# A change to a kernel

A Trainium2 kernel in raw Bass. Each change is traced through the code before it is run; then its result is given, and at the end why.

## The inputs

From the reference program:

~~~python
D_MODEL = 1024
BATCH = 1
SEQ = 512
DEPTH = 2
CHUNK = 64
Q_BLOCK = 128
EPS = 1e-6
MLA_HEADS = 6
MLA_Q_RANK = 256
MLA_KV_RANK = 128
MLA_NOPE = 64
MLA_ROPE = 32
MLA_V = 64
ROPE_THETA = 10000.0
DIFF_HEADS = 6
DIFF_QK = 32
DIFF_V = 2 * DIFF_QK
CH_HEADS = 4
CH_HD = 64
CH_LEFT = 8
CH_BAND = (CH_LEFT + 1) * CHUNK
REL_MAX = 256
N_REL = REL_MAX + CHUNK
MLA_WIDTH = MLA_HEADS * MLA_V
DIFF_WIDTH = DIFF_HEADS * DIFF_V
CH_WIDTH = CH_HEADS * CH_HD
MIX_WIDTH = MLA_WIDTH + DIFF_WIDTH + CH_WIDTH
IN_MLA = MLA_Q_RANK + MLA_KV_RANK + MLA_ROPE
IN_DIFF = 2 * DIFF_HEADS * 2 * DIFF_QK + DIFF_HEADS * DIFF_V
IN_CH = 3 * CH_WIDTH
IN_WIDTH = IN_MLA + IN_DIFF + IN_CH
D_FF = 2816
CONV_W = 3
HEAD_DIM = 64
ROT_DIM = HEAD_DIM // 4
ROPE_THETA_2 = 500000.0
A_Q_HEADS = 8
A_KV_HEADS = 2
A_WINDOW = 128
B_GROUPS = ((128, 1), (512, 4), (2048, 16))
N_B_GROUPS = 3
B_HEADS_PER_GROUP = 4
D_FF_2 = 4 * D_MODEL
PLE_DIM = 256
N_BRANCHES = 2
LN_EPS = 1e-5
B_W = B_HEADS * HEAD_DIM
def setup_inputs(seed=0):
    out = dict(first_inputs(seed))
    for name, value in second_inputs(seed + 1).items():
        if name != "x":
            out[name + "_2"] = value
    return out
def setup_inputs(seed=0):
    import zlib
    import numpy as np
    out = dict(_drawn_inputs(seed))
    spreads = {}
    factors = {'attn_norm': 3.848,
     'mla_q_norm': 8.0,
     'mla_kv_norm': 5.795,
     'diff_norm': 24.944,
     'mla_out_norm': 23.451,
     'chunk_out_norm': 26.044,
     'ffn_norm': 7.211,
     'ffn_conv_b': 6.729,
     'final_norm': 82.061,
     'b_gate_2': 114.825,
     'a_sink_2': 200.0,
     'b_ple_gate_2': 5.865}
    for name, (base, spread) in spreads.items():
        noise = np.random.default_rng([zlib.crc32(name.encode()), seed]).standard_normal(out[name].shape)
        drawn = base * np.exp(spread * noise) if base else spread * noise
        out[name] = __import__('jax').numpy.asarray(drawn.astype(out[name].dtype))
    for name, factor in factors.items():
        out[name] = (out[name] * factor).astype(out[name].dtype)
    return out
~~~

## The kernel

This version passes the check below. Parts that the changes do not touch are left out, as marked.

~~~python
import math
from contextlib import ExitStack
import numpy as np
import concourse.bass as bass
from concourse import mybir
F32 = mybir.dt.float32
F32R = mybir.dt.float32r
I32 = mybir.dt.int32
U8 = mybir.dt.uint8
ALU = mybir.AluOpType
ACT = mybir.ActivationFunctionType
AX = mybir.AxisListType
P = 128
S = 512
NTB = S // P
D = 1024
NC_ = D // P
L = 2
EPS, LN_EPS = 1e-6, 1e-5
NEG = -1e30
UNIT = 1024
RING = 4
MLA_H, MLA_NOPE, MLA_ROPE, MLA_V = 6, 64, 32, 64
MLA_QK = MLA_NOPE + MLA_ROPE
DIFF_H, DIFF_QK, DIFF_V = 6, 32, 64
CH_H, CH_HD, CHUNK, REL_MAX = 4, 64, 64, 256
FF1, FF1_C = 2816, 22
# ... lines 28 to 35 left out
UNITS_1 = 4 + 6 + 4 + 6 + 2 + 1 + 8 + 2 * FF1_C + 8 * len(FF1_GROUPS)
UNITS_2 = 17 + 8 + 24 + 8 + 16 * FF2_GROUPS + 10
N_UNITS = L * (UNITS_1 + UNITS_2)
_COLS = [("attn_norm", 8, L), ("ffn_norm", 8, L), ("q_norm", 2, L), ("kv_norm", 1, L), ("mla_out", 3, L),
         ("diff_norm", 3, L), ("ch_out", 2, L), ("conv", 4 * 44, L), ("final", 8, 1), ("lam", 128, L),
         ("b_gate", 16, L), ("b_ple", 8, L), ("ln1_g", 8, L), ("ln1_b", 8, L), ("ln2_g", 8, L), ("ln2_b", 8, L),
         ("sink", 8, L)]
COL = {}
_at = 0
for _n, _w, _l in _COLS:
    for _i in range(_l):
        COL[_n, _i] = _at
        _at += _w
N_ALL = _at
# ... lines 50 to 57 stand in the diff
    BANK += [_ring[_i % len(_ring)] for _i in range(_n)]
USE = [BANK[:_i].count(BANK[_i]) for _i in range(len(BANK))]
class Seq:
# ... lines 61 to 67 stand in the diff
    at = [k * its // (4 * n_tiles) for k in range(4 * n_tiles)]
    return [at.count(it) for it in range(its)], at[3::4]
class Task:
    def __init__(self, maps, n, kind, scale, vs, base, oc, qb, first, last, **more):
        self.maps, self.n, self.kind, self.scale, self.vs = maps, n, kind, scale, vs
        self.base, self.oc, self.qb, self.first, self.last = base, oc, qb, first, last
        self.more = more
def build(nc, xt, weights, cols, k1, k2, relb, pos_row, pos_col, pt, out):
    ctx = ExitStack()
    with ctx:
        sem = lambda n: ctx.enter_context(nc.semaphore(n))
# ... lines 79 to 92 left out
        hi = [place(f"hi{b}", [P, NC_, S], F32R, buf_at[b]) for b in range(2)]
        lo = [place(f"lo{b}", [P, NC_, S], F32R, buf_at[b] + 8 * KB2) for b in range(2)]
# ... lines 95 to 97 left out
        sq = [place(f"sq{i}", [P, S], F32, take(KB2)) for i in range(4)]
        rx = place("rx", [P, S], F32, take(KB2))
        tmp = [place(f"tmp{i}", [P, S], F32, take(KB2)) for i in range(3)]
# ... lines 101 to 106 left out
        bias = place("bias", [P, CH_H, S], F32, tab_at)
# ... lines 108 to 110 left out
        kc2 = place("kc2", [P, N_K2 + N_ALL - N_COLS], F32, tab_at)
# ... lines 112 to 168 left out
        ohi = O2m("ohi", [P, 6, S], F32R)
        olo = O2m("olo", [P, 6, S], F32R)
# ... lines 171 to 177 left out
        ps = ctx.enter_context(nc.psum_tensor("ps", [P, 8, 512], F32))
        S_BANK, T_BANK, O_BANK = (4, 5, 6), (7, 0), 1
        cv = [ps[:, 4 + i, :] for i in range(2)]
        fv = [ps[:, 6 + i, :] for i in range(2)]
        acc = ps[:, 7, :]
# ... lines 183 to 186 left out
        var = small[:, 80:112].rearrange("p (t w) -> p t w", w=8)
        sdv = small[:, 112:144].rearrange("p (t w) -> p t w", w=8)
        rst = small[:, 144:176].rearrange("p (t w) -> p t w", w=8)
        mb = small[:, 176:224].rearrange("p (g t h) -> p g t h", g=3, t=4)
        db = small[:, 224:272].rearrange("p (g t h) -> p g t h", g=3, t=4)
        lamt = small[:, 272:288]
        rstx = small[:, 288:292]
# ... lines 194 to 199 stand in the diff
                return col[:, c:c + 1]
            c += N_K2 - N_COLS
            return kc2[:, c:c + 1]
        w_loaded = [sem(f"w_loaded{i}") for i in range(RING)]
        w_hi_in = [sem(f"w_hi_in{i}") for i in range(RING)]
        w_split = sem("w_split")
        w_used = sem("w_used")
        part_done = sem("part_done")
        d_free = [sem(f"d_free{i}") for i in range(4)]
# ... lines 209 to 212 left out
        aux_in = sem("aux_in")
        x_ready = sem("x_ready")
        val_ready = sem("val_ready")
        hi_ready = sem("hi_ready")
        lo_ready = sem("lo_ready")
        sq_ready = sem("sq_ready")
# ... lines 219 to 224 stand in the diff
        bc_ready = sem("bc_ready")
        r_ready = sem("r_ready")
        bc_used = sem("bc_used")
        dve_step = sem("dve_step")
# ... lines 229 to 250 left out
        o_done = sem("o_done")
        relu_done = sem("relu_done")
        def tasks_1(b, l):
            ts = []
            for h in range(DIFF_H):
                for qb in range(NTB):
# ... lines 257 to 264 left out
                    ts.append(Task(maps, n, "diff", DIFF_QK ** -0.5, [vd[:, kb, h * 64:h * 64 + 64] for kb in range(qb + 1)],
                                   64 * (h % 2), dq[h // 2], qb, h % 2 == 0 and qb == 0, h % 2 == 1 and qb == NTB - 1,
                                   add=alibi[a][h][:, off:off + n], coef=-slope / DIFF_QK ** -0.5,
                                   alibi=DIFF_H * l + h + 1))
            for h in range(CH_H):
                for qb in range(NTB):
                    n = P * (qb + 1)
                    r = slice(64 * (h % 2), 64 * (h % 2) + 64)
                    ts.append(Task([(cq[b][h // 2][r, qb * P:(qb + 1) * P], ck[b][h // 2][r, 0:n])], n, "norm", CH_HD ** -0.5,
                                   [vc[:, kb, h * 64:h * 64 + 64] for kb in range(qb + 1)],
                                   64 * (h % 2), cq[b][h // 2], qb, h % 2 == 0 and qb == 0, h % 2 == 1 and qb == NTB - 1,
                                   add=bias[:, h, S - n:S]))
            for h in range(MLA_H):
                for qb in range(NTB):
                    n = P * (qb + 1)
                    ts.append(Task([(mq[b][h][0:MLA_QK, qb * P:(qb + 1) * P], mk[b][h][0:MLA_QK, 0:n])], n, "norm", MLA_QK ** -0.5,
                                   [vm[:, kb, h * 64:h * 64 + 64] for kb in range(qb + 1)],
                                   64 * (h % 2), mq[b][h - h % 2], qb, h % 2 == 0 and qb == 0, h % 2 == 1 and qb == NTB - 1,
                                   add=kc1[:, S - n:S]))
            return ts
        def tasks_2(l):
            ts = []
            for h in range(A_QH):
                for qb in range(NTB):
# ... lines 289 to 292 left out
                    ts.append(Task([(aq[h // 2][r, qb * P:(qb + 1) * P], ak[0 if kv == h % 2 else 1][r, k0 * P:k1_ * P])],
                                   n, "sink", HD ** -0.5, [v2[:, kb, kv * 64:kv * 64 + 64] for kb in range(k0, k1_)],
                                   64 * (h % 2), aq[h // 2], qb, h % 2 == 0 and qb == 0, h % 2 == 1 and qb == NTB - 1,
                                   add=kc2[:, K2["wa"] + off:K2["wa"] + off + n], sink=pcol("sink", l, h)))
            for g in range(B_G):
                for h in range(B_HG):
                    for qb in range(NTB):
# ... lines 300 to 306 left out
                        ts.append(Task([(bq[c][r, qb * P:(qb + 1) * P], bk[c][r, k0 * P:k1_ * P])], n, "raw", HD ** -0.5,
                                       [v2[:, kb, vo:vo + 64] for kb in range(k0, k1_)],
                                       64 * (h % 2), bq[c], qb, h % 2 == 0 and qb == 0, h % 2 == 1 and qb == NTB - 1,
                                       add=kc2[:, at:at + n], m=mb[:, g, qb, h:h + 1], d=db[:, g, qb, h:h + 1], g=g,
# ... lines 311 to 321 left out
        in_buf = {l: l % 2 for l in range(L)}
# ... lines 323 to 328 left out
        AT_STATS, AT_SPREAD, AT_Q, AT_K, AT_V, AT_READY = 16, 19, 23, 29, 32, 38
        AT_DIFF, AT_CH, AT_OUT, AT_OUT2, AT_MLA = 41, 45, 48, 50, (52, 59)
        N_ROPE, N_GATE, N_CHAIN = 12, 12, 4
        FILL, FILL_END = pieces(N_ROPE + N_GATE, len(TASKS["2", 0]))
        WBANK = (4, 5, 6, 7, 0, 1)
        block = ctx.enter_context(nc.Block())
        @block.sync
# ... lines 336 to 345 stand in the diff
                    sp.dma_start(raw[s][:, :], weights[i * RING + s]).then_inc(w_loaded[s], 16)
            for c in range(NC_):
                sp.wait_ge(o_done, c + 1)
                sp.dma_start(out[c * P:(c + 1) * P, :], x[:, c, :]).then_inc(out_done, 16)
            sp.wait_ge(out_done, 16 * NC_)
        @block.gpsimd
        def _(pool):
            def load_high(s, i, first=False):
                if not first:
                    pool.wait_ge(w_used, i * RING + (s + 1 - RING))
                pool.dma_start(whi[s][:, :], weights[i * RING + s]).then_inc(w_hi_in[s], 16)
            def low_half(s, i):
                pool.wait_ge(w_loaded[s], i * 16 + 16)
# ... lines 359 to 368 stand in the diff
                for s in range(1, RING):
                    load_high(s, i)
                    low_half(s - 1, i)
            low_half(RING - 1, N_UNITS // RING - 1)
        @block.tensor
        def _(pe):
# ... lines 375 to 381 left out
            def tile(slot, bank, off, step, m, src, kcs, need, wait_unit=None, wait_free=None):
                if wait_unit is not None:
                    pe.wait_ge(w_split, wait_unit)
                if wait_free is not None:
                    pe.wait_ge(d_free[bank], wait_free)
# ... lines 387 to 392 left out
            def dense(n, src, nk, need=None, between=None):
                if need is not None and n > 1:
                    for j in range(2):
                        pe.wait_ge(w_split, q.unit + j + 1)
                        if USE[q.tile + j]:
                            pe.wait_ge(d_free[BANK[q.tile + j]], USE[q.tile + j])
# ... lines 399 to 429 left out
            def spread(bank, src_cols, rows=P):
                for tb in range(NTB):
                    a = src_cols(tb)
                    last = nc.tensor.matmul(ps[:, bank, tb * P:(tb + 1) * P], a, ident, start=True, stop=True)
                return last
            def wide(w):
                return lambda tb: rst[:, tb, w:w + 1].to_broadcast([P, P])
            def sums():
                for tb in range(NTB):
                    last = nc.tensor.matmul(ps[:, 4 + tb, 0:1], rx[:, tb * P:(tb + 1) * P], ones, start=True, stop=True)
                last.then_inc(sum_done, 1)
            def input_norm():
                if q.bca:
                    pe.wait_ge(r_ready, q.bca)
                q.sq += NC_
                pe.wait_ge(sq_used, q.sq)
                sums()
            def input_spread(copied=1):
                pe.wait_ge(rs_ready, q.norm + 1)
                spread(4, wide(0)).then_inc(bc_ready, 1)
                q.norm += 1
                q.bca += copied
# ... lines 452 to 537 left out
            for l in range(L):
                a, b = in_buf[l], 1 - in_buf[l]
                A, B = (hi[a], lo[a]), (hi[b], lo[b])
# ... lines 541 to 551 left out
                M = (mhi, mlo)
                def fill(it):
# ... lines 554 to 585 left out
                    elif AT_V <= it < AT_V + NTB:
                        tb = it - AT_V
# ... lines 588 to 610 left out
                    elif it == AT_CH:
# ... lines 612 to 617 left out
                        last.then_inc(sum_done, 1)
                        q.tile += 1
                    elif it in (AT_OUT, AT_OUT2):
                        if it == AT_OUT:
                            pe.wait_ge(rs_ready, q.norm + 2)
                        for c in ((None, 0), (1, 2))[it == AT_OUT2]:
                            pe.wait_ge(d_free[BANK[q.tile]], USE[q.tile])
# ... lines 625 to 634 left out
                        last.then_inc(bc_ready, 1)
# ... lines 636 to 638 left out
                pe.wait_ge(r_ready, q.bca)
                q.sq += 3
                pe.wait_ge(sq_used, q.sq)
# ... lines 642 to 644 left out
                def mla_factors():
                    pe.wait_ge(rs_ready, q.norm + 1)
                    spread(4, wide(0)).then_inc(bc_ready, 1)
                    q.norm += 1
                dense(8, A, NC_, need, (5, mla_factors))
                need = q.chunk
                q.chunk += NC_
                for i, g in enumerate(FF1_GROUPS):
                    if i == 0:
                        dense(2, B, NC_, need)
                        input_norm()
                        dense(1, B, NC_)
                        input_spread()
                        dense(2 * g - 3, B, NC_)
                    else:
                        dense(2 * g, B, NC_)
# ... lines 661 to 683 stand in the diff
                dense(5, A, NC_, need)
                values(4, 2, 384, A, need, natural)
                values(4, 2, 512, A, need, by4)
                all_read()
                pe.wait_ge(rope_done, L * 7 + 17 * l + 5)
                pe.wait_ge(kcopy, L * 6 + 2 * (l + 1))
                attention(TASKS["2", l], slots_2, lambda it: quarters(FILL[it], A) if it < len(FILL) else None)
                pe.wait_ge(o_free, q.o)
                for k, src in enumerate((mb, db)):
                    for g in range(B_G):
                        bank = WBANK[3 * k + g]
                        for tb in range(NTB):
                            last = nc.tensor.matmul(ps[0:4, bank, tb * P:(tb + 1) * P], src[:, g, tb, :], ident,
# ... lines 697 to 701 left out
                for pair in range(2):
                    for g in range(B_G):
                        bank = WBANK[3 * pair + g]
                        nc.tensor.matmul(ps[:, bank, :], kc2[0:4, K2["sel"] + pair * P:K2["sel"] + (pair + 1) * P],
# ... lines 706 to 709 left out
                for c in range(NC_):
                    tile(q.unit % 4, BANK[q.tile], 0, P, P, M, range(4), None, q.unit + 1, USE[q.tile]).then_inc(part_done, 1)
                    q.tile += 1
                    tile(q.unit % 4, BANK[q.tile], 4 * P, P, P, M, (4, 5), None, q.unit + 1, USE[q.tile]).then_inc(w_used, 1)
                    q.tile += 1
                    q.unit += 1
# ... lines 716 to 722 stand in the diff
                    dense(8, A, NC_, need)
                    fneed = q.chunk
                    q.chunk += 8
                    dense(8, B, NC_, fneed)
                pneed = q.chunk
                q.chunk += 2
                for r in range(2):
                    dense(4, A, NC_)
                    for j in range(4):
                        tile(q.unit % 4, BANK[q.tile], j * P, 4 * P, P, (phi, plo), (0, 1), pneed, q.unit + 1,
# ... lines 733 to 739 stand in the diff
            q = Seq()
            V = nc.vector
            step = [0]
            def link(ins):
                step[0] += 1
                ins.then_inc(dve_step, 1)
# ... lines 746 to 757 left out
            def low(src, dst, i):
                dve.wait_ge(hi_ready, q.chunk + 1)
                V.tensor_tensor(dst[1][:, i, :], src, dst[0][:, i, :].bitcast(F32), ALU.subtract).then_inc(lo_ready, 1)
# ... lines 761 to 772 left out
            def add_square(c, n=NC_):
                q.sq += 1
                dve.wait_ge(sq_ready, q.sq)
                to, so_far = (rx[:, :] if n < NC_ or c == n - 1 else acc), (rx[:, :] if n < NC_ else acc)
                if c == 1:
                    V.tensor_tensor(to, sq[(q.sq - 2) % 4][:, :], sq[(q.sq - 1) % 4][:, :], ALU.add).then_inc(sq_used, 2)
                elif c > 1:
# ... lines 780 to 789 stand in the diff
                for c in range(NC_):
                    dve.wait_ge(hi_ready, q.chunk + 1)
                    V.scalar_tensor_tensor(out=dst[1][:, c, :], in0=x[:, c, :], scalar=gain(c), in1=dst[0][:, c, :].bitcast(F32),
                                           op0=ALU.mult, op1=ALU.subtract).then_inc(lo_ready, 1)
                    q.chunk += 1
                for c in range(NC_):
                    add_square(c)
            def factors(ranges, n_cols, eps, n_chunks, times=None):
                if n_chunks:
                    q.sq += n_chunks
                    dve.wait_ge(sq_used, q.sq)
                else:
                    q.sums += 1
                    dve.wait_ge(sum_done, q.sums)
                for k, (c0, c1, n) in enumerate(ranges):
                    ins = V.tensor_scalar(var[:, :, c0:c1], ps[:, 4:8, c0:c1], 1.0 / n, eps, ALU.mult, ALU.add)
                ins.then_inc(var_ready, 1)
                q.sd += 1
                dve.wait_ge(sd_ready, q.sd)
                if times is None:
                    V.reciprocal(rst[:, :, 0:n_cols], sdv[:, :, 0:n_cols]).then_inc(rs_ready, 1)
                else:
                    link(V.reciprocal(rst[:, :, 0:n_cols], sdv[:, :, 0:n_cols]))
                    V.tensor_scalar(rst[:, :, times[0]:times[1]], rst[:, :, times[0]:times[1]], times[2], None,
                                    ALU.mult).then_inc(rs_ready, 1)
                q.norm += 1
# ... lines 816 to 832 left out
                            V.tensor_tensor_reduce(out=p_ap, in0=s_ap, in1=t.more["add"], scale=-t.scale, scalar=3.0e38,
                                                   op0=ALU.add, op1=ALU.min, accum_out=m_ap).then_inc(s_free, 1)
# ... lines 835 to 837 left out
                                V.scalar_tensor_tensor(out=m_ap, in0=t.more["sink"], scalar=-1.0, in1=m_ap,
                                                       op0=ALU.mult, op1=ALU.min).then_inc(ngm_ready, 1)
# ... lines 840 to 865 left out
            def tables():
                dve.wait_ge(aux_in, 64)
# ... lines 868 to 871 left out
                for qb in range(NTB):
                    off, n = P * (qb * (qb + 1) // 2), P * (qb + 1)
                    V.tensor_scalar(dist[:, off:off + n], posf[:, 0:n], pci[:, qb:qb + 1], None, ALU.subtract).then_inc(tab_ready, 1)
# ... lines 875 to 890 left out
                link(V.tensor_scalar(ang[R, :], ang[R, :], math.pi / 2, None, ALU.add))
                link(V.tensor_scalar(tk[R, :], ang[R, :], math.pi, -2 * math.pi, ALU.is_gt, ALU.mult))
                link(V.tensor_tensor(ang[R, :], ang[R, :], tk[R, :], ALU.add))
                V.tensor_scalar(cos1[R, :], ang[R, :], PI, -PI, ALU.min, ALU.max).then_inc(tab_ready, 1)
                dve.wait_ge(tab_act, 1 + NTB + 2)
                link(V.tensor_scalar(sin1[R, :], sin1[R, :], kc1[R, K1["sign"]:K1["sign"] + 1], None, ALU.mult))
            def rope_96(t):
                if q.rope:
                    dve.wait_ge(rope_done, q.rope)
                q.rope += 1
                link(V.stream_shuffle(tmp[2][R, :], t[R, :], swap16))
# ... lines 902 to 911 stand in the diff
                A, B = (hi[a], lo[a]), (hi[b], lo[b])
                if l:
                    prep(lambda c: pcol("attn_norm", 1, c), A)
                factors([(0, 1, D)], 1, EPS, 0)
                dve.wait_ge(rs_ready, q.norm)
                V.tensor_copy(rstx, rst[:, :, 0]).then_inc(tab_ready, 1)
# ... lines 918 to 920 left out
                link(V.tensor_tensor(tmp[2][:, 0:64].rearrange("p (a d) -> p a d", a=2), lv[:, 0:4:2, :], lv[:, 1:4:2, :], ALU.mult))
                V.reduce_sum(lamt[:, 0:2], tmp[2][:, 0:64].rearrange("p (a d) -> p a d", a=2), axis=AX.X).then_inc(tab_ready, 1)
                q.bca += 1
                dve.wait_ge(r_ready, l * 2 + 1)
# ... lines 925 to 930 left out
                dve.wait_ge(tab_act, NTB + 2 + l + 1)
                link(V.tensor_tensor(lamt[:, 4:5], lamt[:, 3:4], lamt[:, 2:3], ALU.subtract))
                link(V.tensor_scalar(lamt[:, 4:5], lamt[:, 4:5], -li, None, ALU.add))
                dve.wait_ge(aux_in, 64 + 16 * l)
# ... lines 935 to 938 left out
                def side(it):
                    if it - 1 in FULL_END:
# ... lines 941 to 944 left out
                        if i == 4:
                            dve.wait_ge(d_free[BANK[q.tile - 2]], USE[q.tile - 2] + 1)
                            rope_96(kr)
                    elif it == AT_STATS + 1:
                        q.sq += 3
                        dve.wait_ge(sq_used, q.sq)
                        sums = ps[:, BANK[q.tile], 0:8].rearrange("p (t w) -> p t w", w=2)
                        V.tensor_scalar(var[:, :, 0:1], sums[:, :, 0:1], 1.0 / 256, EPS, ALU.mult, ALU.add).then_inc(var_ready, 1)
                        V.tensor_scalar(var[:, :, 1:2], sums[:, :, 1:2], 1.0 / 128, EPS, ALU.mult, ALU.add).then_inc(free(), 1)
# ... lines 954 to 984 left out
                    elif it == AT_CH + 1:
                        q.sums += 1
                        dve.wait_ge(sum_done, q.sums)
                        sums = ps[:, BANK[q.tile], 0:24].rearrange("p (t w) -> p t w", w=6)
                        V.tensor_scalar(var[:, :, 2:8], sums, 1.0 / 64, EPS, ALU.mult, ALU.add).then_inc(free(), 1)
                        sums = ps[:, BANK[q.tile], 0:4].rearrange("p (t w) -> p t w", w=1)
# ... lines 991 to 1013 left out
                dve.wait_ge(bc_ready, q.norm)
# ... lines 1015 to 1023 left out
                dve.wait_ge(r_ready, l * 2 + 2)
                ff = 0
                for g in FF1_GROUPS:
                    for c in range(g):
# ... lines 1028 to 1032 left out
                        for k in range(2):
                            q.aux += 1
                            dve.wait_ge(act_step, q.aux)
                            j = fc + 22 * k
                            link(V.scalar_tensor_tensor(out=cv[k], in0=hb[k][:, 1:S + 1], scalar=cw(1, j), in1=cv[k],
                                                        op0=ALU.mult, op1=ALU.add))
                            V.scalar_tensor_tensor(out=cv[k], in0=hb[k][:, 0:S], scalar=cw(0, j), in1=cv[k],
                                                   op0=ALU.mult, op1=ALU.add).then_inc(tab_ready, 1)
                        q.aux += 1
                        dve.wait_ge(act_step, q.aux)
                        o = fv[q.val % 2]
                        dve.wait_ge(lo_ready, q.chunk - 1)
                        V.tensor_tensor(o, gt[:, :], cv[0], ALU.mult).then_inc(val_ready, 1)
# ... lines 1046 to 1056 stand in the diff
            A, B = (hi[0], lo[0]), (hi[1], lo[1])
# ... lines 1058 to 1081 stand in the diff
                    if i and not last:
                        dve.wait_ge(hi_ready, q.chunk + 1)
# ... lines 1084 to 1089 stand in the diff
                    tile_ready()
                    bank = BANK[q.tile]
                    dve.wait_ge(rope_done, q.rope)
                    q.rope += 1
                    link(V.tensor_tensor(tmp[0][:, :], ps[:, bank, :], sin2, ALU.mult))
                    V.tensor_tensor(tmp[2][:, :], ps[:, bank, :], cos2, ALU.mult).then_inc(free(), 1)
                    link(V.stream_shuffle(tmp[1][:, :], tmp[0][:, :], swap8))
                    to, a_, b_ = dst[:, :], tmp[2][:, :], tmp[1][:, :]
                    if r > 1:
                        to = to.rearrange("p (r i) -> p i r", r=r)
                        a_, b_ = (v.rearrange("p (i r) -> p i r", r=r) for v in (a_, b_))
                    V.tensor_tensor(to, a_, b_, ALU.add).then_inc(rope_done, 1)
# ... lines 1102 to 1118 left out
                for g in range(B_G):
                    V.tensor_tensor(m_[g][H4, :], m_[g][H4, :], rowt[H4, :], ALU.subtract).then_inc(wexp_in, 1)
# ... lines 1121 to 1152 left out
                for c in range(NC_):
                    tile_ready()
                    V.scalar_tensor_tensor(out=x[:, c, :], in0=x[:, c, :], scalar=ALPHA, in1=ps[:, BANK[q.tile], :],
                                           op0=ALU.mult, op1=ALU.add).then_inc(free(), 1)
                    dve.wait_ge(d_free[BANK[q.tile - 1]], USE[q.tile - 1] + 1)
                    add_x(c)
                layer_norm(l, 1, False)
                for g in range(FF2_GROUPS):
                    for c in range(8):
# ... lines 1162 to 1166 left out
                        dve.wait_ge(d_free[bank], USE[q.tile - 1] + 1)
                        low(o, B, c)
                    for c in range(NC_):
                        tile_ready()
                        V.scalar_tensor_tensor(out=x[:, c, :], in0=x[:, c, :], scalar=ALPHA if g == 0 else 1.0,
                                               in1=ps[:, BANK[q.tile], :], op0=ALU.mult, op1=ALU.add).then_inc(free(), 1)
                dve.wait_ge(aux_in, 64 + 16 * (L + 1) + 16 * l)
                for c in range(2):
                    low(praw[:, c, :], (phi, plo), c)
                for r in range(2):
                    q.tile += 4
                    q.unit += 4
                    for j in range(4):
                        dve.wait_ge(d_free[BANK[q.tile - 4]], USE[q.tile - 4] + 1)
                        tile_ready(last=(j == 3))
                        bank = BANK[q.tile]
                        dve.wait_ge(x_ready, q.x)
                        V.tensor_tensor(cv[0], sq[j][:, :], ps[:, bank, :], ALU.mult).then_inc(free(), 1)
                        dve.wait_ge(d_free[bank], USE[q.tile - 1] + 1)
                        V.tensor_tensor(x[:, 4 * r + j, :], x[:, 4 * r + j, :], cv[0], ALU.add).then_inc(x_ready, 1)
                        q.x += 1
                        dve.wait_ge(x_ready, q.x)
                        add_x(4 * r + j)
                layer_norm(l, 2, l == L - 1)
        @block.scalar
        def _(act):
            q = Seq()
            A_ = nc.scalar.activation
            act.dma_start(kc1[:, :], k1).then_inc(par_in, 16)
            act.dma_start(col[:, 0:N_COLS // 2], cols[:, 0:N_COLS // 2]).then_inc(par_in, 16)
# ... lines 1197 to 1204 stand in the diff
                where = where or (lambda i, k: tmp[k % 2][:, :])
                for i in range(n):
                    q.val += 1
                    act.wait_ge(val_ready, q.val)
                    high(where(i, q.val - 1), dst, at + i)
            def square(src):
                if q.sq >= 4:
                    act.wait_ge(sq_used, q.sq - 3)
                A_(sq[q.sq % 4][:, :], src, ACT.Square).then_inc(sq_ready, 1)
                q.sq += 1
            def x_written(c):
                t = q.tile - NC_ + c
                act.wait_ge(d_free[BANK[t]], USE[t] + 1)
            def prep(gain, dst, ready=True):
                for c in range(NC_):
# ... lines 1220 to 1223 left out
                    A_(dst[0][:, c, :], x[:, c, :], ACT.Copy, scale=gain(c)).then_inc(hi_ready, 1)
                for c in range(NC_):
                    square(x[:, c, :])
            def root(n_cols):
# ... lines 1228 to 1233 stand in the diff
                    q.unit += 1
                else:
                    act.wait_ge(part_done, q.part + 1)
                    q.part += 1
            def free():
                b = d_free[BANK[q.tile]]
                q.tile += 1
                return b
            def take_values(dst, n_units, n, at, scale=None):
                q.unit += n_units
                act.wait_ge(w_used, q.unit)
                for tb in range(NTB):
                    kw = {"scale": rstx[:, tb:tb + 1]} if scale else {}
                    A_(dst[:, tb, at:at + n], ps[:, 4 + tb, 0:n], ACT.Copy, **kw).then_inc(v_free, 1)
            def attention(ts, slots, side=None):
                n = len(ts)
                for it in range(n + 3):
                    if it < n:
                        t, pb = ts[it], slots(it)[0]
                        for m in range(len(t.maps)):
                            s = q.s
                            act.wait_ge(s_free, s + 1)
                            if t.kind == "sink":
                                q.sink += 1
                                act.wait_ge(ngm_ready, q.sink)
# ... lines 1259 to 1263 left out
                    if 0 <= it - 2 < n:
# ... lines 1265 to 1268 left out
                        A_(slots(it - 2)[1][t.id % 2][:, 0:t.n], ps[:, T_BANK[t.id % 2], 0:t.n], ACT.Copy).then_inc(pt_ready, 1)
                    if 0 <= it - 3 < n and ts[it - 3].last:
                        t = ts[it - 3]
                        act.wait_ge(pv_done, t.id + 1)
                        src = ps[:, O_BANK, :]
                        g = t.more.get("g", 0)
                        if g:
                            r = B_RES[g]
                            A_(t.oc[:, :].rearrange("p (i r) -> p r i", r=r), src.rearrange("p (r i) -> p r i", r=r),
                               ACT.Copy).then_inc(o_free, 1)
                        else:
                            A_(t.oc[:, :], src, ACT.Copy).then_inc(o_free, 1)
                        q.o += 1
                    if side:
# ... lines 1283 to 1288 stand in the diff
            for l in range(L):
                a, b = in_buf[l], 1 - in_buf[l]
                A, B = (hi[a], lo[a]), (hi[b], lo[b])
                if l:
                    prep(lambda c: pcol("attn_norm", 1, c), A)
                root(1)
                q.norm += 1
                act.wait_ge(bc_ready, q.norm)
                A_(rx[:, :], ps[:, 4, :], ACT.Copy).then_inc(r_ready, 1)
                tabs += 2
                act.wait_ge(tab_ready, tabs)
                A_(lamt[:, 2:4], lamt[:, 0:2], ACT.Exp).then_inc(tab_act, 1)
                if l == 0:
                    for qb in range(NTB):
# ... lines 1303 to 1305 left out
                        A_(dist[:, off:off + n], dist[:, off:off + n], ACT.Abs).then_inc(tab_act, 1)
                    tabs += 1
                    act.wait_ge(tab_ready, tabs)
                    A_(sin1[R, :], sin1[R, :], ACT.Sin).then_inc(tab_act, 1)
                    A_(cos1[R, :], cos1[R, :], ACT.Sin).then_inc(tab_act, 1)
# ... lines 1311 to 1316 left out
                def slope_times_distance(h):
                    A_(alibi[a][h][:, :], dist[:, :], ACT.Copy,
                       scale=TASKS["1", l][NTB * h].more["coef"]).then_inc(alibi_ready, 1)
                def side(it):
                    if it % 4 == 2 and it < 4 * DIFF_H - 4:
                        slope_times_distance(it // 4 + 1)
                    if it == FULL_END[2] + 2:
                        for i in range(3):
                            act.wait_ge(d_free[BANK[q.tile + i]], USE[q.tile + i] + 1)
                            square(cc[i][:, :])
                        q.tile += 8
                    elif it == AT_STATS + 1:
                        act.wait_ge(d_free[BANK[q.tile]], USE[q.tile] + 1)
# ... lines 1330 to 1349 left out
                    elif AT_V + 1 <= it < AT_V + 1 + NTB:
                        tb = it - AT_V - 1
# ... lines 1352 to 1379 left out
                if l + 1 < L:
                    act.dma_start(bias[:, :, :], relb[l + 1]).then_inc(aux_in, 16)
                else:
                    act.dma_start(kc2[:, :], k2).then_inc(aux_in, 16)
                act.wait_ge(o_free, q.o)
                square(mq[b][4][:, :])
                for b_ in (2, 3):
                    act.wait_ge(d_free[b_], q.freed(b_))
# ... lines 1388 to 1398 left out
                act.wait_ge(bc_ready, q.norm)
                A_(rx[:, :], ps[:, 4, :], ACT.Copy).then_inc(r_ready, 1)
                ff = 0
                for g in FF1_GROUPS:
                    for c in range(g):
                        fc = ff + c
                        for k in range(2):
                            j = fc + 22 * k
                            act.wait_ge(d_free[BANK[q.tile]], USE[q.tile] + 1)
                            q.tile += 1
                            q.unit += 1
                            A_(cv[k], hb[k][:, 2:S + 2], ACT.Identity, bias=pcol("conv", l, 3 * 44 + j),
                               scale=pcol("conv", l, 2 * 44 + j)).then_inc(act_step, 1)
                        tabs += 2
                        act.wait_ge(tab_ready, tabs)
                        A_(gt[:, :], cv[1], ACT.Silu).then_inc(act_step, 1)
                        split_high(1, A, c, where=lambda i, k: fv[k % 2])
                    ff += g
                    q.tile += 8
                    q.unit += 8
# ... lines 1419 to 1425 stand in the diff
            def layer_norm(l, which, last):
                b_ = f"ln{which}_b"
                for c in range(NC_):
# ... lines 1429 to 1444 stand in the diff
                act.wait_ge(rope_done, 7 * L + 17 * l + 5)
                A_(ak[1][0:64, :], ak[0][64:128, :], ACT.Copy).then_inc(kcopy, 1)
                A_(ak[1][64:128, :], ak[0][0:64, :], ACT.Copy).then_inc(kcopy, 1)
                take_values(v2, 4, 384, 0)
# ... lines 1449 to 1451 left out
                def gate(j):
                    tile_ready()
                    A_(gate_s[j][:, :], ps[:, BANK[q.tile], :], ACT.Identity,
                       bias=pcol("b_gate", l, 8 * (j % 2) + j // 2)).then_inc(free(), 1)
# ... lines 1456 to 1460 left out
                for k in range(2):
                    for g in range(B_G):
                        act.wait_ge(row_done, 6 * l + 3 * k + g + 1)
                        dst, src = bk[3 * k + g][0:4, :], ps[0:4, WBANK[3 * k + g], :]
                        r = B_RES[g]
                        if g:
                            dst, src = dst.rearrange("p (i r) -> p r i", r=r), src.rearrange("p (r i) -> p r i", r=r)
                        A_(dst, src, ACT.Copy).then_inc(row_ready, 1)
# ... lines 1469 to 1471 left out
                for g in range(B_G):
                    act.wait_ge(wexp_in, 3 * l + g + 1)
                    A_(bk[g][0:4, :], bk[g][0:4, :], ACT.Exp, scale=-1.0).then_inc(wexp, 1)
# ... lines 1475 to 1480 left out
                for b in (2, 3):
                    act.wait_ge(d_free[b], q.freed(b))
                for c in range(NC_):
                    for k in range(2):
                        gs = gate_s[2 * c + k]
                        A_(gs[:, :], gs[:, :], ACT.Sigmoid).then_inc(gate_ready, 1)
# ... lines 1487 to 1517 left out
def weight_stream(a):
# ... lines 1519 to 1531 left out
    def wide(w, k):
        for r in range(0, w.shape[0], k * P):
            unit(w[r:r + k * P])
# ... lines 1535 to 1597 left out
def constants():
# ... lines 1599 to 1610 left out
    k2 = np.zeros((P, N_K2), np.float32)
    c3 = np.arange(384)[None] - P
    k2[:, K2["wa"]:K2["wa"] + 384] = np.where(abs(p - c3) > 128, NEG, 0.0)
    k2[:, K2["w0"]:K2["w0"] + 384] = np.where(abs(p - c3) > 64, NEG, 0.0)
    c1 = np.arange(P)[None]
    k2[:, K2["w1"]:K2["w1"] + P] = np.where(abs(p - c1) > 64, NEG, 0.0)
    k2[:, K2["w2"]:K2["w2"] + P] = np.where((p - c1) % (B_DIL[2] // B_RES[2]) != 0, NEG, 0.0)
    inv = np.float32(500000.0) ** (-np.arange(0, 16, 2, dtype=np.float32) / np.float32(16))
    ang = (np.arange(S, dtype=np.float32)[:, None] * inv[None]).astype(np.float32)
    cos, sin = np.cos(ang.astype(np.float64)).T, np.sin(ang.astype(np.float64)).T
    k2[:, K2["cos"]:K2["cos"] + S] = 1
# ... lines 1622 to 1627 stand in the diff
            k2[2 * pair + h, at:at + 64] = 1
    return k1, k2
def kernel(**inputs):
    import concourse.bacc as bacc
    from concourse.bass_utils import run_bass_kernel_spmd
    a = {k: np.asarray(v) for k, v in inputs.items()}
    k1, k2 = constants()
# ... lines 1635 to 1653 left out
~~~

## The check

Each version is built for the chip and then run in the instruction-level simulator with its race detector on. The run must end, and the outputs must be finite and agree with the reference within bounds. A version can fail by a data race, a semaphore race, a deadlock, NaN or inf, wrong values, a read of memory that it has not written, or a refusal by the build. The simulator fills memory that was never written with NaN and refuses most reads of bytes that still belong to an earlier tile.

## Change 1, to the kernel above

~~~diff
--- before.py
+++ after.py
@@ -50,8 +50,8 @@
 N_COLS = COL["b_gate", 0]
 K1 = dict(mask=0, ident=512, halves=640, ones=642, inv=643, sign=644)
 N_K1 = 645
-K2 = dict(wa=0, w0=384, w1=768, w2=896, cos=1024, sin=1536, sel=2048)
-N_K2 = 2304
+K2 = dict(wa=0, w0=384, w1=768, w2=896, cos=1024, sin=1536, sel=2048, avg=2304, eps=2432)
+N_K2 = 2434
 BANK = []
 for _n, _ring in ([(6, (0, 1, 2, 3)), (30, (2, 3)), (8 + 2 * FF1_C + 8 * len(FF1_GROUPS), (0, 1, 2, 3))] * L
                   + [(5, (0, 1, 2, 3)), (12 + 2 * NC_, (2, 3)), (2 * NC_ + 8 + 16 * FF2_GROUPS + 16, (0, 1, 2, 3))] * L):
@@ -61,7 +61,7 @@
     def __init__(self):
         self.unit = self.tile = self.part = self.vgrp = self.chunk = self.val = self.sq = self.norm = 0
         self.s = self.task = self.o = self.x = self.rope = self.kcopy = self.bca = self.bcd = self.mu = 0
-        self.sink = self.sd = self.var = self.sums = self.aux = self.quarter = 0
+        self.sink = self.root = self.mean = self.back = self.sd = self.var = self.sums = self.aux = self.quarter = 0
     def freed(self, bank):
         return BANK[:self.tile].count(bank)
 def pieces(n_tiles, its):
@@ -194,6 +194,9 @@
         ident = kc1[:, K1["ident"]:K1["ident"] + P]
         ones = kc1[:, K1["ones"]:K1["ones"] + 1]
         halves = kc1[:, K1["halves"]:K1["halves"] + 2]
+        avg = kc2[:, K2["avg"]:K2["avg"] + P]
+        eps_of = lambda k: kc2[0:1, K2["eps"] + k:K2["eps"] + k + 1]
+        root_row = tmp[2][0:1, :]
         def pcol(name, layer, j):
             c = COL[name, layer] + j
             if c < N_COLS:
@@ -219,6 +222,9 @@
         sq_used = sem("sq_used")
         sum_done = sem("sum_done")
         x_summed = sem("x_summed")
+        mean_ready = sem("mean_ready")
+        row_rooted = sem("row_rooted")
+        x_back = sem("x_back")
         var_ready = sem("var_ready")
         sd_ready = sem("sd_ready")
         rs_ready = sem("rs_ready")
@@ -336,10 +342,15 @@
         def _(sp):
             def first_unit(s):
                 sp.dma_start(raw[s][:, :], weights[s]).then_inc(w_loaded[s], 16)
-            for c in range(NC_):
-                if c < RING:
-                    first_unit(c)
+            def first_x(c):
                 sp.dma_start(x[:, c, :], xt[c * P:(c + 1) * P, :]).then_inc(x_in[c], 16)
+            for c in range(2):
+                first_x(c)
+                first_unit(c)
+            for c in range(2, NC_):
+                first_x(c)
+            for s in range(2, RING):
+                first_unit(s)
             with sp.Fori(1, N_UNITS // RING) as i:
                 for s in range(RING):
                     sp.wait_ge(w_split, i * RING + (s + 1 - RING))
@@ -359,10 +370,13 @@
                 pool.wait_ge(w_hi_in[s], i * 16 + 16)
                 nc.gpsimd.tensor_tensor(wlo[s][:, :], raw[s][:, :], whi[s][:, :].bitcast(F32),
                                         ALU.subtract).then_inc(w_split, 1)
-            for s in range(RING):
+            for s in range(2):
                 load_high(s, 0, True)
-            for s in range(RING - 1):
+            for s in range(2):
                 low_half(s, 0)
+            for s in range(2, RING):
+                load_high(s, 0, True)
+            low_half(2, 0)
             with pool.Fori(1, N_UNITS // RING) as i:
                 load_high(0, i)
                 low_half(RING - 1, i - 1)
@@ -661,23 +675,38 @@
                     fneed = q.chunk
                     q.chunk += g
                     dense(8, A, g, fneed)
-            input_norm()
-            input_spread(copied=0)
-            A, B = (hi[0], lo[0]), (hi[1], lo[1])
-            M = (ohi, olo)
-            def layer_norm():
-                q.mu += NC_ - 1
-                pe.wait_ge(x_summed, q.mu)
-                sums()
-                pe.wait_ge(rs_ready, q.norm + 1)
-                spread(3, wide(0)).then_inc(bc_ready, 1)
-                q.norm += 1
-                q.sq += NC_
-                pe.wait_ge(sq_used, q.sq)
-                sums()
+            def factor_from_row():
+                q.root += 1
+                pe.wait_ge(row_rooted, q.root)
+                for tb in range(NTB):
+                    last = nc.tensor.matmul(ps[:, 5, tb:tb + 1], root_row[:, tb * P:(tb + 1) * P], ones[0:1, :],
+                                            start=True, stop=True)
+                last.then_inc(sum_done, 1)
                 pe.wait_ge(rs_ready, q.norm + 1)
                 spread(4, wide(0)).then_inc(bc_ready, 1)
                 q.norm += 1
+            pe.wait_ge(r_ready, q.bca)
+            pe.wait_ge(aux_in, 64 + 16 * L)
+            pe.wait_ge(sq_used, q.sq + NC_ - 1)
+            nc.tensor.matmul(ps[0:1, 4, :], avg[:, 0:1], rx[:, :], start=True, stop=False)
+            q.sq += NC_
+            pe.wait_ge(sq_ready, q.sq)
+            nc.tensor.matmul(ps[0:1, 4, :], avg[:, 0:1], sq[(q.sq - 1) % 4][:, :], start=False, stop=True).then_inc(sq_used, 1)
+            factor_from_row()
+            A, B = (hi[0], lo[0]), (hi[1], lo[1])
+            M = (ohi, olo)
+            def layer_norm(x_sem, x_count):
+                q.mu += NC_ - 2
+                pe.wait_ge(x_summed, q.mu)
+                nc.tensor.matmul(ps[:, 3, :], avg, rx[:, :], start=True, stop=False)
+                pe.wait_ge(x_sem, x_count)
+                nc.tensor.matmul(ps[:, 3, :], avg, x[:, NC_ - 1, :], start=False, stop=True).then_inc(mean_ready, 1)
+                for c in range(NC_):
+                    q.sq += 1
+                    pe.wait_ge(sq_ready, q.sq)
+                    nc.tensor.matmul(ps[0:1, 4, :], avg[:, 0:1], sq[(q.sq - 1) % 4][:, :], start=(c == 0),
+                                     stop=(c == NC_ - 1)).then_inc(sq_used, 1)
+                factor_from_row()
             for l in range(L):
                 need = q.chunk
                 q.chunk += NC_
@@ -716,7 +745,7 @@
                 need = q.chunk
                 q.chunk += NC_
                 dense(8, B, NC_, need)
-                layer_norm()
+                layer_norm(d_free[BANK[q.tile - 1]], USE[q.tile - 1] + 1)
                 need = q.chunk
                 q.chunk += NC_
                 for g in range(FF2_GROUPS):
@@ -733,7 +762,7 @@
                              USE[q.tile]).then_inc(w_used if j == 3 else part_done, 1)
                         q.tile += 1
                     q.unit += 1
-                layer_norm()
+                layer_norm(x_ready, 3 * NC_ * l + 2 * NC_)
             assert q.unit == N_UNITS, (q.unit, N_UNITS)
         @block.vector
         def _(dve):
@@ -780,10 +809,10 @@
                     dve.wait_ge(sq_used, q.sq - 1)
                     V.tensor_tensor(to, so_far, sq[(q.sq - 1) % 4][:, :], ALU.add).then_inc(sq_used, 1)
             def add_x(c):
-                if c:
+                if 0 < c < NC_ - 1:
                     if c > 1:
                         dve.wait_ge(x_summed, q.mu)
-                    V.tensor_tensor(rx[:, :] if c == NC_ - 1 else acc, x[:, 0, :] if c == 1 else acc, x[:, c, :],
+                    V.tensor_tensor(rx[:, :] if c == NC_ - 2 else acc, x[:, 0, :] if c == 1 else acc, x[:, c, :],
                                     ALU.add).then_inc(x_summed, 1)
                     q.mu += 1
             def prep(gain, dst):
@@ -902,10 +931,12 @@
                 V.tensor_tensor(tmp[2][R, :], tmp[2][R, :], sin1[R, :], ALU.mult)
                 link(V.tensor_tensor(t[R, :], t[R, :], cos1[R, :], ALU.mult))
                 V.tensor_tensor(t[R, :], t[R, :], tmp[2][R, :], ALU.add).then_inc(rope_done, 1)
-            def residual():
+            def residual(after=None):
                 for c in range(NC_):
                     tile_ready()
                     V.tensor_tensor(x[:, c, :], x[:, c, :], ps[:, BANK[q.tile], :], ALU.add).then_inc(free(), 1)
+                    if after and c:
+                        after(c)
             kr = tmp[1]
             for l in range(L):
                 a, b = in_buf[l], 1 - in_buf[l]
@@ -1046,11 +1077,15 @@
                         q.val += 1
                         low(o, A, c)
                     ff += g
-                    residual()
-            for c in range(NC_):
-                add_square(c)
-            factors([(0, 1, D)], 1, EPS, 0)
-            dve.wait_ge(bc_ready, q.norm)
+                    residual((lambda c: add_square(c - 1, NC_ - 1)) if l == L - 1 and ff == FF1_C else None)
+            def factor_from_row():
+                q.sums += 1
+                dve.wait_ge(sum_done, q.sums)
+                V.reciprocal(rst[:, :, 0], ps[:, 5, 0:4]).then_inc(rs_ready, 1)
+                q.norm += 1
+                dve.wait_ge(bc_ready, q.norm)
+            q.sq += 1
+            factor_from_row()
             produce(NC_, lambda c, o: V.scalar_tensor_tensor(out=o, in0=x[:, c, :], scalar=pcol("final", 0, c), in1=ps[:, 4, :],
                                                              op0=ALU.mult, op1=ALU.mult),
                     (hi[0], lo[0]), where=lambda i, k: x[:, i, :])
@@ -1058,24 +1093,20 @@
             cos2, sin2 = kc2[:, K2["cos"]:K2["cos"] + S], kc2[:, K2["sin"]:K2["sin"] + S]
             def layer_norm(l, which, last):
                 g_, b_ = f"ln{which}_g", f"ln{which}_b"
-                q.sums += 1
-                dve.wait_ge(sum_done, q.sums)
-                V.tensor_scalar(rst[:, :, 0:1], ps[:, 4:8, 0:1], -1.0 / D, None, ALU.mult).then_inc(rs_ready, 1)
-                q.norm += 1
-                dve.wait_ge(bc_ready, q.norm)
+                q.mean += 1
+                dve.wait_ge(mean_ready, q.mean)
                 for c in range(NC_):
-                    V.tensor_tensor(x[:, c, :], x[:, c, :], ps[:, 3, :], ALU.add).then_inc(x_ready, 1)
+                    V.tensor_tensor(x[:, c, :], x[:, c, :], ps[:, 3, :], ALU.subtract).then_inc(x_ready, 1)
                     q.x += 1
-                    if c:
-                        add_square(c - 1)
-                add_square(NC_ - 1)
-                factors([(0, 1, D)], 1, LN_EPS, 0)
-                dve.wait_ge(bc_ready, q.norm)
+                q.sq += NC_
+                factor_from_row()
                 v0 = q.val
                 for i in range(NC_ + 1):
                     if i < NC_:
                         if i >= 2:
                             dve.wait_ge(*((o_done, i - 1) if last else (lo_ready, q.chunk)))
+                            if not last:
+                                dve.wait_ge(x_back, q.back + i - 1)
                         V.scalar_tensor_tensor(out=tmp[(v0 + i) % 2][:, :], in0=x[:, i, :], scalar=pcol(g_, l, i),
                                                in1=ps[:, 4, :], op0=ALU.mult, op1=ALU.mult).then_inc(val_ready, 1)
                         q.val += 1
@@ -1084,6 +1115,9 @@
                         V.scalar_tensor_tensor(out=A[1][:, i - 1, :], in0=tmp[(v0 + i - 1) % 2][:, :], scalar=pcol(b_, l, i - 1),
                                                in1=A[0][:, i - 1, :].bitcast(F32), op0=ALU.add, op1=ALU.subtract).then_inc(lo_ready, 1)
                         q.chunk += 1
+                if not last:
+                    q.back += NC_
+                    dve.wait_ge(x_back, q.back)
             dve.wait_ge(aux_in, 64 + 16 * L)
             for l in range(L):
                 def rope_tile(dst, r):
@@ -1197,8 +1231,6 @@
             act.dma_start(col[:, N_COLS // 2:N_COLS], cols[:, N_COLS // 2:N_COLS]).then_inc(par_in, 16)
             act.dma_start(cos1[:, :].bitcast(I32), pos_row).then_inc(aux_in, 16)
             act.dma_start(small[:, 296:300].bitcast(I32), pos_col).then_inc(aux_in, 16)
-            act.dma_start(bias[:, 0:2, :], relb[0][:, 0:2, :]).then_inc(aux_in, 16)
-            act.dma_start(bias[:, 2:4, :], relb[0][:, 2:4, :]).then_inc(aux_in, 16)
             def high(src, dst, i, **kw):
                 A_(dst[0][:, i, :], src, ACT.Identity if kw else ACT.Copy, **kw).then_inc(hi_ready, 1)
             def split_high(n, dst, at=0, where=None):
@@ -1228,6 +1260,9 @@
                 q.var += 1
                 act.wait_ge(var_ready, q.var)
                 A_(sdv[:, :, 0:n_cols], var[:, :, 0:n_cols], ACT.Sqrt).then_inc(sd_ready, 1)
+            def row_root(k):
+                act.wait_ge(sq_used, q.sq)
+                A_(root_row, ps[0:1, 4, :], ACT.Sqrt, bias=eps_of(k)).then_inc(row_rooted, 1)
             def tile_ready(last=True):
                 if last:
                     act.wait_ge(w_used, q.unit + 1)
@@ -1283,6 +1318,8 @@
                         side(it)
             act.wait_ge(par_in, 48)
             prep(lambda c: pcol("attn_norm", 0, c), (hi[0], lo[0]), ready=False)
+            act.dma_start(bias[:, 0:2, :], relb[0][:, 0:2, :]).then_inc(aux_in, 16)
+            act.dma_start(bias[:, 2:4, :], relb[0][:, 2:4, :]).then_inc(aux_in, 16)
             R = slice(64, 96)
             tabs = 0
             kr = tmp[1]
@@ -1419,7 +1456,8 @@
             for c in range(NC_):
                 x_written(c)
                 square(x[:, c, :])
-            root(1)
+            act.wait_ge(aux_in, 64 + 16 * L)
+            row_root(0)
             q.norm += 1
             split_high(NC_, (hi[0], lo[0]), where=lambda i, k: x[:, i, :])
             A, B = (hi[0], lo[0]), (hi[1], lo[1])
@@ -1429,16 +1467,14 @@
                     q.x += 1
                     act.wait_ge(x_ready, q.x)
                     square(x[:, c, :])
-                root(1)
+                row_root(1)
                 for c in range(NC_):
                     q.val += 1
                     act.wait_ge(val_ready, q.val)
                     src = tmp[(q.val - 1) % 2][:, :]
-                    ins = A_(x[:, c, :], src, ACT.Identity, bias=pcol(b_, l, c))
-                    if last:
-                        ins.then_inc(o_done, 1)
-                    else:
+                    if not last:
                         high(src, A, c, bias=pcol(b_, l, c))
+                    A_(x[:, c, :], src, ACT.Identity, bias=pcol(b_, l, c)).then_inc(o_done if last else x_back, 1)
             for l in range(L):
                 q.tile += 5
                 q.unit += 5
@@ -1622,6 +1658,9 @@
     for b in (0, 64):
         k2[b:b + 16, K2["cos"]:K2["cos"] + S] = np.concatenate([cos, cos])
         k2[b:b + 16, K2["sin"]:K2["sin"] + S] = np.concatenate([sin, -sin])
+    k2[:, K2["avg"]:K2["avg"] + P] = 1.0 / D
+    k2[:, K2["eps"]] = EPS
+    k2[:, K2["eps"] + 1] = LN_EPS
     for pair in range(2):
         for h in range(2):
             at = K2["sel"] + pair * P + h * 64
~~~

### Trace

1. Hunks in order.
 - K2 gains `avg=2304, eps=2432`, and N_K2 goes from 2304 to 2434.
 - Seq gains `root`, `mean`, `back`.
 - New views: `avg`, `eps_of`, `root_row` (partition 0 of `tmp[2]`).
 - New semaphores: `mean_ready`, `row_rooted`, `x_back`.
 - sync and gpsimd: the first loads are reordered.
 - PE: `factor_from_row` uses banks 4 and 5 and `root_row`. `layer_norm(x_sem, x_count)` writes the mean into bank 3 and squares into `ps[0:1, 4, :]`.
 - DVE: `add_x` stops at c = 6. `residual(after)` adds squares on the way. `layer_norm` subtracts bank 3 and waits on `x_back`.
 - ACT: the bias DMAs move after `prep`, `row_root` replaces `root`, and the order of `high` and the write to x is swapped.
 - `constants()` fills avg and eps.

2. Constants. `kc2` is N_K2 + N_ALL - N_COLS wide. From b_gate on the columns are (16+8+8+8+8+8+8)·2 = 128, so the width is 2434 + 128 = 2562 floats, or 10248 bytes, against 9728 before. It is placed at `tab_at`, as is `bias` (8192 bytes). Lines 101 to 110, which say what follows in that region, are left out, so no finding rests on this. The avg slice 2304..2431 and eps 2432, 2433 are filled in `constants()` and arrive with the `kc2` DMA.

3. First loads. Is the split order kept? gpsimd runs `load_high` 0,1, `low_half` 0,1, `load_high` 2,3, `low_half(2, 0)`, and the loop does `low_half(RING - 1, i - 1)`. Units are split 0,1,2,3 as before, each behind `w_loaded[s]` and `w_hi_in[s]`. sync issues every x chunk and slot once, each with its own semaphore. This closes.

4. Bias DMAs. Four increments of 16 still precede any later `aux_in` step in the printed ACT code, and DVE waits for `aux_in, 64`, the full sum. `prep` waits on nothing that those DMAs provide. The order holds.

5. End of the first stack. In the last `residual`, `after(c)` for c = 1..7 calls `add_square(c - 1, 7)`. Call 0 waits for the first square and raises nothing, call 1 raises `sq_used` by 2, calls 2..6 by 1 each: 7 in all. ACT's squares wait for `sq_used, q.sq - 3`; the fifth needs 1, supplied by call 1, so there is no cycle. PE waits for `q.sq + NC_ - 1`, multiplies `rx`, waits for the eighth square, multiplies it and adds the last 1. ACT's `row_root` waits for all eight. PE waits on `aux_in, 64 + 16 * L` before reading `avg`, and ACT waits on the same before reading eps.

6. Are banks 4 and 5 free there? `cv[0]` and `cv[1]` live in them. DVE's last use precedes its residual adds, and ACT's precedes its squares; PE waits on a count that both feed. The second matmul has `start=False` in the same bank, with no other group opened there in between, so it adds. `factor_from_row` writes four separate columns of bank 5, each with `start=True`. The PSUM page of the Trainium skill says that flag clears bits and not data, so the earlier columns survive. DVE reads `ps[:, 5, 0:4]` behind `sum_done`.

7. `root_row`. ACT writes it, PE reads it behind `row_rooted`, and DVE's next use of `tmp[2]` in `rope_tile` comes after its `sum_done` wait. The next ACT write comes after `sq_used` from squares that themselves follow DVE's `x_ready`. Ordered both ways.

8. `layer_norm` on PE: may bank 3 be written at that point? The lines are `q.mu += NC_ - 2`, `pe.wait_ge(x_summed, q.mu)`, then `nc.tensor.matmul(ps[:, 3, :], avg, rx[:, :], start=True, stop=False)`. Only after that comes `pe.wait_ge(x_sem, x_count)`. `x_summed` is now raised by `add_x` for c = 1..6, so for the first call the wait is for 6, met when chunk 6 is added.

9. Which bank holds the residual tile of chunk 7? In the second stack each layer's segments are 5 tiles, then `12 + 2 * NC_` = 28, then a segment over ring (0,1,2,3) restarting at bank 0. The third begins with the 16 tiles of the `M` loop (two per c), followed by `dense(8, B, NC_, need)`. Counts agree: 5 from `dense(5, A, ...)`, 28 from the 24 tiles of `FILL` plus 4 of `N_CHAIN`, and `2 * NC_ + 8` = 24. Chunk c of the last dense is tile 16 + c of that segment. Chunk 0 is bank 0, chunk 3 is bank 3, chunk 6 is tile 22 in bank 2, chunk 7 is tile 23 in bank 3.

10. Run the end of that loop. DVE at c = 6 reads bank 2, frees it, waits, and does `add_x(6)`, raising `x_summed` to 6. DVE then goes to c = 7: `tile_ready()`, then `scalar_tensor_tensor` with `in1=ps[:, BANK[q.tile], :]`, which is bank 3, and `free()`. PE, having issued tile 23 into bank 3, is released by `x_summed` = 6 and issues the mean matmul into bank 3 with `start=True`. Does anything hold PE until DVE has read bank 3? The wait that says so is `d_free[BANK[q.tile - 1]], USE[q.tile - 1] + 1`, passed as `x_sem`, and it stands behind the first matmul. The old code waited for all seven sums, the last of which follows the read of chunk 7. That cover is gone.

11. So PE's write of `ps[:, 3, :]` and DVE's read of the same 512 columns on all partitions are unordered. The PSUM page says two engines on one bank and quadrant are not arbitrated. Here the write also replaces the tile DVE still needs: the residual of chunk 7 would become a partial mean.

12. The second call is alike. The segment ends after 24 + 16·FF2_GROUPS + 16 tiles, a multiple of 4, so the last tile of `r = 1, j = 3` is again bank 3. DVE reads it into `cv[0]` after `add_x(6)`, while PE waits for `x_ready` only after its first matmul.

13. Remaining places. `x_ready` count 3·NC_·l + 2·NC_: 8 from the first norm, 8 from the PLE adds, 8 from the second norm, so 16, then 40; it agrees. `x_back`: DVE waits for `q.back + i - 1` before reusing a `tmp`, ACT raises it after both its reads, and the last pass uses `o_done`. The printed waits form no cycle.

14. Weighing. The unordered pair at bank 3 holds on every schedule, first met in the first `layer_norm` of layer 0. Wrong values would follow from it, but a race detector meets the access itself. The unseen region behind `kc2` is a lesser risk. Forecast: the run is expected to fail with a data race on PSUM bank 3 between the mean matmul and DVE's read of chunk 7.

Verdict before the run: it fails with a data race (chance of passing: 4 in 100).

### Result

The version failed with a data race.

~~~text
PsumBankConflict: PSUM bank conflict (core 0): DVE READ(ps) and the earlier PE WRITE(ps) both use PSUM bank 3, partitions 0-31, and nothing orders them: the earlier instruction is PE instruction #7459 and engine DVE is only synchronized with PE instructions through #7458.
Prior Instruction I-8292 :  PE Matmult wait:S[x_summed]>=6 out=[dt.float32@ps_set+1536:[[4096, 128], [1, 512]]] in=[dt.float32@rx_70_set:[[512, 128], [1, 512]], dt.float32@kc2_81_set+2304:[[2562, 128], [1, 128]]] start_tensor_calc=True stop_tensor_calc=False tile_size=(128, 128) tile_position=(0, 0) 
Current Instruction I-18377 : DVE TensorScalarPtr wait:S[w_used]>=255 out=[dt.float32@x_49_set+3584:[[4096, 128], [1, 512]]] in=[dt.float32@x_49_set+3584:[[4096, 128], [1, 512]], 1.4142135623730951, dt.float32@ps_set+1536:[[4096, 128], [1, 512]]] op0=AluOpType.mult reverse0=False op1=AluOpType.add reverse1=False apply_transpose=False is_tensor_scalar_addr=False is_scalar_tensor_tensor=True is_tensor_tensor_scan=False negate_second_output=False  update:S[d_free3]++1
~~~

## Trying a fix

Step 10 found this fault: the PE Matmult that waits only for `S[x_summed]>=6` is the `avg`/`rx` matmul, and DVE's TensorScalarPtr updating `d_free3` is chunk 7's residual read. The `x_sem` wait must precede that first write; step 12's second call shares the cure.

~~~diff
--- before.py
+++ after.py
@@ -699,6 +699,6 @@
                 q.mu += NC_ - 2
                 pe.wait_ge(x_summed, q.mu)
+                pe.wait_ge(x_sem, x_count)
                 nc.tensor.matmul(ps[:, 3, :], avg, rx[:, :], start=True, stop=False)
-                pe.wait_ge(x_sem, x_count)
                 nc.tensor.matmul(ps[:, 3, :], avg, x[:, NC_ - 1, :], start=False, stop=True).then_inc(mean_ready, 1)
                 for c in range(NC_):
~~~

Both mean matmuls now follow DVE's last read of bank 3: by `d_free[3]` in the first call, by `x_ready` in the second. DVE needs nothing from the mean before those increments, so the moved wait adds no cycle, and no count or space changes. The remaining risk is a later fault that the race hid, in the new `root_row`, `x_back` or square accumulation paths; their printed orders appear closed. A pass is likely. Chance of passing: 86 in 100.

The patched version passed the check.

The run confirms that the order closes the bank 3 conflict and that no hidden fault shows in the simulator; the patched version was not run on a chip. The patch cures the fault in both calls. It gives up running the first mean matmul beside chunk 7's add, though DVE is still spared the seventh sum. The second call waits for `x_ready`, which DVE raises with the add that follows the bank's read.

## Why change 1 failed

The deciding rule comes from the PSUM page of the Trainium skill: accesses of two engines to one bank and quadrant must be ordered by software. Before the change, the wait for all seven sums protected the write of bank 3, then `spread(3, wide(0))`, since the last sum followed DVE's read of chunk 7.

A chip would be exposed too (not run): the PSUM page says collisions are not arbitrated and raise an error, and an early matmul would also overwrite chunk 7's tile.

The trace in hindsight. Steps 8 to 10 decided it and hold: the wait for 6, tile 23 in bank 3, and the bank's own wait placed after the first matmul. The message confirms the pair, and layer 0 as the first place, since the wait is for 6 only in the first call.

Step 9's count of 4 `N_CHAIN` tiles rests on left-out lines; step 4's claim that `prep` needs none of the moved DMAs partly does. Step 12's second place, at the end of the `r` loop, lacked the same order by the printed code; no run tested it alone, and the patched version orders both calls through the one function. The pass settles step 2's doubt about the wider `kc2` for the simulator. Step 2 wrongly counts line 107, which places `bias`, among the left-out lines; it is printed.

To carry over. When a change lowers the count that an engine waits for, recheck every access that the old count ordered: here, the read of the last tile in the PSUM bank that the early matmul overwrites.
